# A change to a kernel

A Trainium2 kernel in raw Bass. Each change is traced through the code before it is run; then its result is given, and at the end why.

## The inputs

From the reference program:

~~~python
D_MODEL = 1024
BATCH = 1
SEQ = 512
DEPTH = 2
GRID_W = 64
CTX_LEN = 256
EPS = 1e-6
F32 = jnp.float32
N_EVEN = (DEPTH + 1) // 2
N_ODD = DEPTH // 2
SSD_HEADS = 16
SSD_HEAD_DIM = 64
SSD_INNER = SSD_HEADS * SSD_HEAD_DIM
SSD_GROUPS = 2
SSD_R = SSD_HEADS // SSD_GROUPS
SSD_STATE = 128
SSD_BC = SSD_GROUPS * SSD_STATE
SSD_CHUNK = 128
DT_MIN = 1e-3
DT_MAX = 1e-1
MLSTM_HEADS = 4
MLSTM_QK_DIM = 128
MLSTM_V_DIM = 256
MLSTM_QK = MLSTM_HEADS * MLSTM_QK_DIM
MLSTM_INNER = MLSTM_HEADS * MLSTM_V_DIM
MLSTM_CHUNK = 128
CONV_K = 3
CONV_CH = SSD_INNER + 2 * SSD_BC + 2 * MLSTM_QK
CONV_SPLITS = (SSD_INNER, SSD_BC, SSD_BC, MLSTM_QK, MLSTM_QK)
EVEN_SPLITS = (CONV_CH, SSD_INNER, MLSTM_INNER, MLSTM_INNER, 2 * SSD_HEADS, 2 * MLSTM_HEADS, 2 * MLSTM_HEADS)
EVEN_PROJ = sum(EVEN_SPLITS)
EVEN_MIX = SSD_INNER + MLSTM_INNER
ATT_HEAD_DIM = 64
SWA_HEADS = 8
SWA_KV_HEADS = 2
DENSE_HEADS = 8
DENSE_KV_HEADS = 2
WINDOW = 128
BLOCK = 128
ROPE_THETA = 10000.0
N_GROUPS = 4
~~~

The reference program's inputs, by name, type and shape:

~~~text
x: float32 [1, 512, 1024]
c: float32 [1, 1024]
ctx: float32 [1, 256, 1024]
c_ctx: float32 [1024]
ada_w: float32 [2, 1024, 6144]
ada_b: float32 [2, 6144]
norm1_w: float32 [2, 1024]
norm2_w: float32 [2, 1024]
ev_w_in: float32 [1, 1024, 5680]
ev_conv_w: float32 [1, 3, 2560]
ev_conv_b: float32 [1, 2560]
ev_dt_bias: float32 [1, 2, 16]
ev_a_log: float32 [1, 2, 16]
ev_d_skip: float32 [1, 16]
ev_ssd_norm_w: float32 [1, 1024]
ev_ig_bias: float32 [1, 2, 4]
ev_fg_bias: float32 [1, 2, 4]
ev_mlstm_norm_w: float32 [1, 1024]
ev_w_out: float32 [1, 2048, 1024]
od_w_in: float32 [1, 1024, 1536]
od_sink: float32 [1, 8]
od_q_norm_w: float32 [1, 64]
od_k_norm_w: float32 [1, 64]
od_w_out: float32 [1, 1024, 1024]
moe_w_group: float32 [2, 1024, 4]
moe_w_expert: float32 [2, 1024, 16]
moe_w_gate: float32 [2, 4, 4, 1024, 256]
moe_w_up: float32 [2, 4, 4, 1024, 256]
moe_w_down: float32 [2, 4, 4, 256, 1024]
final_norm_w: float32 [1024]
~~~

## The kernel

This version passes the check below. Parts that the changes do not touch are left out, as marked.

~~~python
from contextlib import ExitStack
import numpy as np
import concourse.bass as bass
from concourse import mybir
from concourse.alu_op_type import AluOpType as ALU
F32 = mybir.dt.float32
BF16 = mybir.dt.bfloat16
I32 = mybir.dt.int32
ACT = mybir.ActivationFunctionType
AX = mybir.AxisListType
P = 128
D = 1024
KD = D // P
DEPTH = 2
CTX, SEQ = 256, 512
TOK = CTX + SEQ
NT = TOK // P
CT = CTX // P
EPS = 1e-6
BANK = 512
SSD_HEADS, SSD_P, SSD_GROUPS, SSD_STATE = 16, 64, 2, 128
ML_HEADS, ML_QK, ML_V = 4, 128, 256
# ... lines 23 to 27 left out
NDT, NML = 2 * SSD_HEADS, 2 * ML_HEADS
# ... lines 29 to 31 left out
def wait_alone(eng, sem, value, passed):
    eng.wait_ge(sem, value)
    eng.sem_inc(passed, 1)
# ... lines 35 to 47 left out
class Kit:
# ... lines 49 to 67 left out
    def keep(self, name, shape, dt=F32):
        return self.stack.enter_context(self.nc.sbuf_tensor(name, shape, dt))
def phase_adaln(kit):
# ... lines 71 to 73 left out
    with ExitStack() as st:
# ... lines 75 to 78 left out
        bias = sb("ada_bias", [2, DEPTH * W6])
        rows = sb("ada_rows", [2, DEPTH * W6])
        ring = sb("ada_ring", [P, RING, KD, BANK])
        pt = st.enter_context(nc.psum_tensor("ada_pt", [P, BANK], F32))
        ps = [st.enter_context(nc.psum_tensor(f"ada_ps{s}", [P, BANK], F32)) for s in range(RING)]
# ... lines 84 to 92 left out
        def _(sp):
# ... lines 94 to 98 left out
            sp.dma_start(bias[:, :], A["ada_b"].rearrange("l n -> (l n)").partition_broadcast(2)).then_inc(c_loaded, 16)
# ... lines 100 to 108 left out
        def _(act):
# ... lines 110 to 112 left out
            nc.scalar.copy(ccol[:, :], pt[:, 0:16]).then_inc(ccol_ready, 1)
        @block.tensor
        def _(pe):
# ... lines 116 to 119 left out
            nc.tensor.transpose(pt[:, 0:16], csil[:, :], consts[0:16, 0:16]).then_inc(col_done, 1)
# ... lines 121 to 144 left out
def phase_columns(kit):
    nc, A, consts = kit.nc, kit.A, kit.consts
    with ExitStack() as st:
# ... lines 148 to 150 left out
        rows_loaded, turned, cols_ready, scaled = (kit.sem(x) for x in ("prow_loaded", "col_turned", "cols_ready", "scaled"))
# ... lines 152 to 172 left out
        def _(dve):
            dve.wait_ge(turned, 1)
            nc.vector.tensor_copy(kit.pcol[:, :], pp[:, 0:NCOL]).then_inc(cols_ready, 1)
            nc.vector.tensor_copy(kit.mcol[:, :, :, :, :].rearrange("p a b c k -> p (a b c k)"),
                                  pp[:, 128:192]).then_inc(cols_ready, 1)
            dve.wait_ge(cols_ready, 2)
# ... lines 179 to 183 left out
def phase_norm_in(kit, layer, sources):
    nc, consts, aT = kit.nc, kit.consts, kit.aT
    with ExitStack() as st:
# ... lines 187 to 189 left out
        ps = [st.enter_context(nc.psum_tensor(f"ni{layer}_ps{j}", [P, KD, P], F32)) for j in range(2)]
# ... lines 191 to 194 left out
        groups, before = [], 0
# ... lines 196 to 206 left out
        def _(act):
            act.sem_inc(x_free, 1)
            act.sem_inc(x_free, 1)
            for src, tile0, pairs, cond, base in groups:
                with act.Fori(0, pairs) as i:
# ... lines 212 to 214 left out
                    for j in range(2):
# ... lines 216 to 218 left out
                        nc.scalar.activation(xn[:, j, :], x[:, j, :], ACT.Copy, scale=rs[:, j, 1:2]).then_inc(xn_ready, 1)
                        act.wait_ge(xn_ready, i * 2 + (base + j + 1))
                        act.sem_inc(x_free, 1)
                    for j in range(2):
                        act.wait_ge(turned, i * 2 + (base + j + 1))
                        for k in range(KD // 2):
                            last = nc.scalar.activation(aT[:, k, bass.ds(i * 256 + (tile0 + j) * P, P)], ps[j][:, k, :], ACT.Identity,
                                                        scale=kit.scale1[:, cond, layer, k:k + 1],
                                                        bias=kit.mcol[:, cond, layer, 0, k:k + 1])
# ... lines 228 to 256 left out
def host_consts():
# ... lines 258 to 270 left out
    c[:, C_FWD + 3] = r >= ML_HEADS
    return c
def phase_in_even(kit):
# ... lines 274 to 281 left out
    with ExitStack() as st:
# ... lines 283 to 292 left out
        sc = {n: sb("s" + n, [NDT, w]) for n, w in (("bias", 1), ("alog", 1), ("na", 1), ("tot", NT), ("cd", NT))}
# ... lines 294 to 302 left out
        S = lambda n: kit.sem("ie_" + n)
# ... lines 304 to 326 left out
        def zvo_out(eng, copy, parity):
            with eng.Fori(0, ZITER) as i:
                for n in range(parity, 2 * NT, 2):
# ... lines 330 to 332 left out
                    copy(stage[s][:, :], pu[s // 2][:, parity * BANK:(parity + 1) * BANK]).then_inc(z_taken[s], 1)
        def gates(dve, V, ch):
            TT, TS, STT, SCAN = V.tensor_tensor, V.tensor_scalar, V.scalar_tensor_tensor, V.tensor_tensor_scan
# ... lines 336 to 338 left out
            def pick(dst, f, b, mf, mb):
                ch(TS(dst, f, mf, None, ALU.mult))
                ch(STT(dst, b, mb, dst, ALU.mult, ALU.add))
# ... lines 342 to 344 left out
            ch(TS(r["x"][:, :], r["x"][:, :], sc["bias"][:, :], None, ALU.add))
            ch(TS(g["i"][:, :], g["i"][:, :], gc["ib"][:, :], None, ALU.add))
            ch(TS(g["x"][:, :], g["x"][:, :], gc["fb"][:, :], None, ALU.add))
            STT(r["e"][:, :], r["x"][:, :], -1.0, r["x"][:, :], ALU.mult, ALU.min)
            STT(g["e"][:, :], g["x"][:, :], -1.0, g["x"][:, :], ALU.mult, ALU.min).then_inc(act_needs, 1)
# ... lines 350 to 363 left out
            ch(STT(r["dt"][:, :], r["x"][:, :], 0.0, r["ln"][:, :], ALU.max, ALU.add))
            ch(TS(r["da"][:, :], r["dt"][:, :], sc["na"][:, :], -1.0, ALU.mult, ALU.mult))
            ch(STT(g["lf"][:, :], g["x"][:, :], 0.0, g["ln"][:, :], ALU.min, ALU.subtract))
# ... lines 367 to 387 left out
            ch(TT(g["M"][:, :], g["mm"][:, :], g["b"][:, :], ALU.subtract))
            ch(TT(g["g"][:, :], g["i"][:, :], g["b"][:, :], ALU.subtract))
            pick(gc["end"][:, :], g["M"][:, P - 1:TOK:P], g["M"][:, 0:TOK:P], fwd8, bwd8)
            ch(TT(chunks(r["f"]), sc["tot"][:, :].unsqueeze(2).to_broadcast([NDT, NT, P]), chunks(r["ac"]), ALU.subtract))
            ch(TT(chunks(g["bf"]), gc["min"][:, :].unsqueeze(2).to_broadcast([NML, NT, P]), chunks(g["M"]), ALU.subtract))
            ch(TT(chunks(g["bb"]), chunks(g["g"]), gc["end"][:, :].unsqueeze(2).to_broadcast([NML, NT, P]), ALU.subtract))
            ch(TT(gc["end2"][:, :], gc["min"][:, :], gc["end"][:, :], ALU.subtract))
# ... lines 395 to 403 left out
        def _(sp):
            small = [(sc["bias"][:, :], A["ev_dt_bias"].rearrange("a d h -> (a d h)")), (sc["alog"][:, :], A["ev_a_log"].rearrange("a d h -> (a d h)")),
# ... lines 406 to 416 left out
            with sp.Fori(1, ITER) as i:
# ... lines 418 to 420 left out
                sp.dma_start(y_rows[:, bass.ds((i - 1) * SHARE, SHARE), :], zeros[:, :].unsqueeze(1).to_broadcast([P, SHARE, D])).then_inc(y_cleared, 16)
# ... lines 422 to 536 left out
        def _(act):
            with act.Fori(0, ITER) as i:
                for h in range(2):
                    for t in range(2):
                        c = i * 4 + 2 * h + t
                        act.wait_ge(u_ready, c + 1)
                        nc.scalar.activation(y[h][t][:, :], pu[t][:, 0:TOK], ACT.Identity, scale=pcol[:, bass.ds(c + (COL_W + NCH), 1)],
                                             bias=pcol[:, bass.ds(c + COL_B, 1)]).then_inc(y_begun, 1)
# ... lines 545 to 551 left out
            for n, (dst, src, func, scale) in enumerate(((r["e"], r["e"], ACT.Exp, 1.0), (g["e"], g["e"], ACT.Exp, 1.0), (sc["na"], sc["alog"], ACT.Exp, 1.0),
                                                         (r["ln"], r["w"], ACT.Ln, 1.0), (g["ln"], g["w"], ACT.Ln, 1.0))):
                act.wait_ge(act_needs, 1 if n < 3 else 2)
                nc.scalar.activation(dst[:, :], src[:, :], func, scale=scale).then_inc(act_gave, 1)
            act.wait_ge(act_needs, 3)
            nc.scalar.activation(packS[64:96, :], r["ac"][:, :], ACT.Exp)
            nc.scalar.activation(r["f"][:, :], r["f"][:, :], ACT.Exp)
            nc.scalar.activation(sc["cd"][:, :], sc["tot"][:, :], ACT.Exp)
            nc.scalar.activation(packM[32:40, :], g["bf"][:, :], ACT.Exp)
            nc.scalar.activation(g["bb"][:, :], g["bb"][:, :], ACT.Exp)
            nc.scalar.activation(packM[96:104, :], g["mm"][:, :], ACT.Exp, scale=-1.0)
            nc.scalar.activation(gc["sd"][:, :], gc["end2"][:, :], ACT.Exp).then_inc(act_gave, 1)
            for s in (0, 2):
                act.sem_inc(z_taken[s], 1)
            zvo_out(act, nc.scalar.copy, 0)
            act.wait_ge(packs_turned, 1)
            nc.scalar.copy(kit.tokM[:, :, :].rearrange("p t c -> p (t c)"), px[1][:, :, :, :].rearrange("p a b c -> p (a b c)")[:, 0:NT * P])
        @block.vector
        def _(dve):
# ... lines 571 to 611 left out
            for s in (1, 3):
                dve.sem_inc(z_taken[s], 1)
            zvo_out(dve, V.tensor_copy, 1)
            dve.wait_ge(packs_turned, 1)
            V.tensor_copy(kit.tokS[:, :, :].rearrange("p t c -> p (t c)"), px[0][:, :, :, :].rearrange("p a b c -> p (a b c)")[:, 0:NT * P])
def phase_recurrent(kit):
    nc, consts = kit.nc, kit.consts
    HD, MV = SSD_HEADS * SSD_P, ML_HEADS * ML_V
    NV1 = ML_V + 1
    feat_v = kit.feat[8:NCH, :, :].rearrange("c p t -> p c t")
    with ExitStack() as st:
        sb = lambda n, s, d=F32: st.enter_context(nc.sbuf_tensor(f"rc_{n}", s, d))
        two = lambda n, s: [sb(f"{n}{d}", s) for d in range(2)]
        ps = lambda n, s: st.enter_context(nc.psum_tensor(f"rc_{n}", s, F32))
        bcq = two("bcq", [P, 12, P])
        xb = two("xb", [P, HD + SSD_GROUPS * SSD_STATE])
        kt = two("kt", [P, ML_HEADS, ML_QK])
# ... lines 629 to 635 stand in the diff
        hst, hcd = two("hst", [P, SSD_HEADS, SSD_P]), sb("hcd", [P, SSD_HEADS, SSD_P])
        cst = two("cst", [P, ML_HEADS, NV1])
        cdb, sdb, sdc = sb("cdb", [P, NDT, NT]), sb("sdb", [P, NML, NT]), sb("sdc", [P, ML_HEADS])
        den = sb("den", [P, 2, ML_HEADS])
        ps_cb, ps_qk = ps("ps_cb", [P, BANK]), ps("ps_qk", [P, BANK])
        ps_y, ps_o, ps_n = ps("ps_y", [P, HD]), ps("ps_o", [P, HD]), ps("ps_n", [P, MV])
# ... lines 642 to 649 stand in the diff
        scores_taken, mt_ready, pt_ready, yoff_taken, yo_ready, num_taken, ho_ready, h_ready, c_ready = (
            S(n) for n in ("scores_taken", "mt_ready", "pt_ready", "yoff_taken", "yo_ready", "num_taken", "ho_ready", "h_ready", "c_ready"))
        chain_v = S("chain_v")
        block = st.enter_context(nc.Block())
        SEGMENTS = ((0, CT, CT - 1), (CT, NT, NT + CT - 1))
        def spare(turn):
            return 1 if turn == SEGMENTS[0][2] else 2
        def steps(eng, body):
            for start, end, turn in SEGMENTS:
                with eng.Fori(start, end) as i:
                    for d in range(2):
                        body(i, d, i if d == 0 else turn - i, turn)
        @block.sync
        def _(sp):
            sp.dma_start(cdb[:, :, :], kit.cd_rows.partition_broadcast(P)).then_inc(decays_loaded, 16)
            sp.dma_start(sdb[:, :, :], kit.sd_rows.partition_broadcast(P)).then_inc(decays_loaded, 16)
            def load(i, d, T, turn):
                wait_alone(sp, slot_free[d], i + 1, passed)
                rows = bass.ds(T * P, P)
                for dst, src in ((mt[d][:, :, :], kit.ac_rows[16 * d:16 * d + 16, rows].partition_broadcast(P)),
                                 (pt[d][:, :, :], kit.M_rows[4 * d:4 * d + 4, rows].partition_broadcast(P)),
# ... lines 671 to 673 left out
                                 (v1[d][:, :, 0:ML_V], kit.zvo[rows, D:2 * D].rearrange("p (h v) -> p h v", v=ML_V))):
                    sp.dma_start(dst, src).then_inc(loaded[d], 16)
            steps(sp, load)
        @block.gpsimd
        def _(pool):
            G = nc.gpsimd
            for d in range(2):
                G.memset(v1[d][:, :, ML_V:NV1], 1.0)
                G.memset(hst[d][:, :, :], 0.0)
                G.memset(cst[d][:, :, :], 0.0)
                G.memset(yo[d][:, :, :], 0.0)
                G.memset(ho[d][:, :, :], 0.0)
            G.memset(kit.yacc[:, :, :], 0.0)
            G.memset(kit.hacc[:, :, :], 0.0).then_inc(begun, 1)
            pool.wait_ge(begun, 1)
            pool.sem_inc(added, 1)
            pool.wait_ge(decays_loaded, 32)
            def add_up(n, d, T, count):
                wait_alone(pool, yo_ready, n + 1, passed)
                G.tensor_tensor(kit.yacc[:, bass.ds(T, 1), :].rearrange("p a x -> p (a x)"), kit.yacc[:, bass.ds(T, 1), :].rearrange("p a x -> p (a x)"),
                                yo[d][:, :, :].rearrange("p h x -> p (h x)"), ALU.add)
                pool.wait_ge(ho_ready, n + 1)
                G.tensor_tensor(kit.hacc[:, bass.ds(T, 1), :].rearrange("p a x -> p (a x)"), kit.hacc[:, bass.ds(T, 1), :].rearrange("p a x -> p (a x)"),
                                ho[d][:, :, :].rearrange("p h x -> p (h x)"), ALU.add).then_inc(added, 1)
                wait_alone(pool, added, count, passed)
            def step(i, d, T, turn):
# ... lines 700 to 710 stand in the diff
                    last = G.tensor_tensor(dst[d][:, :, :], xs, cols, ALU.mult)
                last.then_inc(x_ready, 1)
                G.tensor_tensor(kw[d][:, :, :], kt[d][:, :, :], colM[d][:, 64 + 4 * d:68 + 4 * d].unsqueeze(2).to_broadcast([P, ML_HEADS, ML_QK]),
                                ALU.mult).then_inc(kw_ready, 1)
                if d == 0:
                    add_up(n, 1, turn + 1 - i, n + spare(turn) + 1)
                else:
                    add_up(n, 0, i, n + spare(turn) + 1)
                wait_alone(pool, h_ready, n + 1, passed)
                G.tensor_tensor(hcd[:, :, :], hst[d][:, :, :], cdb[:, 16 * d:16 * d + 16, bass.ds(T, 1)].to_broadcast([P, SSD_HEADS, SSD_P]),
                                ALU.mult).then_inc(hcd_ready, 1)
            for start, end, turn in SEGMENTS:
                with pool.Fori(start, end) as i:
                    for d in range(2):
                        step(i, d, i if d == 0 else turn - i, turn)
                add_up(2 * end, 1, turn + 1 - end, 2 * end + spare(turn) + 1)
        @block.scalar
# ... lines 728 to 736 stand in the diff
                    last = nc.scalar.activation(inter[d][:, h, :], ps_n[:, h * ML_V:(h + 1) * ML_V], ACT.Copy,
                                                scale=colM[d][:, 32 + 4 * d + h:33 + 4 * d + h])
                last.then_inc(inter_ready, 1)
            steps(act, step)
        @block.tensor
        def _(pe):
            MM = nc.tensor.matmul
            for d in range(2):
                pe.sem_inc(slot_free[d], 1)
            pe.wait_ge(begun, 1)
# ... lines 747 to 764 stand in the diff
                    last = MM(ps_y[:, h * SSD_P:(h + 1) * SSD_P], mt[d][:, h, :], xdt[d][:, h, :], start=True, stop=True)
                last.then_inc(ydiag_ready, 1)
                pe.wait_ge(pt_ready, n + 1)
                pe.wait_ge(inter_ready, n + 1)
                for h in range(ML_HEADS):
                    MM(ps_n[:, h * ML_V:(h + 1) * ML_V], pt[d][:, h, :], v1[d][:, h, 0:ML_V], start=True, stop=True)
                for h in range(ML_HEADS):
                    MM(ps_cb[:, h:h + 1], bcq[d][:, 4 + h, :], cst[d][:, h, ML_V:NV1], start=True, stop=True)
                    last = MM(ps_cb[:, 4 + h:5 + h], pt[d][:, h, :], v1[d][:, h, ML_V:NV1], start=True, stop=True)
                last.then_inc(num_ready, 1)
                pe.wait_ge(yoff_taken, n + 1)
                for g in range(SSD_GROUPS):
                    last = MM(ps_o[:, g * BANK:(g + 1) * BANK], xb[d][:, HD + g * P:HD + (g + 1) * P], xde[d][:, g * 8:g * 8 + 8, :], start=True, stop=True)
                last.then_inc(hloc_ready, 1)
                pe.wait_ge(kw_ready, n + 1)
                pe.wait_ge(yo_ready, n + 2)
                for h in range(ML_HEADS):
                    MM(ps_y[:, h * ML_V:(h + 1) * ML_V], kw[d][:, h, :], v1[d][:, h, 0:ML_V], start=True, stop=True)
                for h in range(ML_HEADS):
                    last = MM(ps_qk[:, h:h + 1], kw[d][:, h, :], v1[d][:, h, ML_V:NV1], start=True, stop=True)
                last.then_inc(cloc_ready, 1)
                pe.wait_ge(cloc_ready, n + 1)
                pe.sem_inc(slot_free[d], 1)
            steps(pe, step)
        @block.vector
        def _(dve):
            V = nc.vector
            TT, STT = V.tensor_tensor, V.scalar_tensor_tensor
# ... lines 793 to 799 stand in the diff
            def step(i, d, T, turn):
# ... lines 801 to 806 stand in the diff
                dve.wait_ge(scores_ready, n + 1)
                ch(TT(cbm[d][:, :, :], ps_cb[:, 0:SSD_GROUPS * P].rearrange("p (g l) -> p g l", l=P), mask.unsqueeze(1).to_broadcast([P, SSD_GROUPS, P]), ALU.mult))
                ch(STT(qkm[d][:, :, :], ps_qk[:, :].rearrange("p (h l) -> p h l", l=P), float(ML_QK) ** -0.5,
# ... lines 810 to 818 stand in the diff
                   colS[d][:, 64 + 16 * d:80 + 16 * d].unsqueeze(2).to_broadcast([P, SSD_HEADS, SSD_P]), ALU.mult).then_inc(yoff_taken, 1)
                dve.wait_ge(yoff_taken, n + 1)
                dve.wait_ge(ydiag_ready, n + 1)
                TT(yo[d][:, :, :], yo[d][:, :, :], ps_y[:, :].rearrange("p (h x) -> p h x", x=SSD_P), ALU.add).then_inc(yo_ready, 1)
                dve.wait_ge(num_ready, n + 1)
                ch(TT(den[:, 0, :], ps_cb[:, 0:4], colM[d][:, 32 + 4 * d:36 + 4 * d], ALU.mult))
                ch(TT(den[:, 0, :], den[:, 0, :], ps_cb[:, 4:8], ALU.add))
                ch(STT(den[:, 1, :], den[:, 0, :], -1.0, den[:, 0, :], ALU.mult, ALU.max))
                ch(TT(den[:, 1, :], den[:, 1, :], colM[d][:, 96 + 4 * d:100 + 4 * d], ALU.max))
                ch(V.reciprocal(den[:, 0, :], den[:, 1, :]))
                ch(TT(ho[d][:, :, :], ps_n[:, :].rearrange("p (h x) -> p h x", x=ML_V), inter[d][:, :, :], ALU.add))
                dve.sem_inc(num_taken, 1)
                TT(ho[d][:, :, :], ho[d][:, :, :], den[:, 0, :].unsqueeze(2).to_broadcast([P, ML_HEADS, ML_V]), ALU.mult).then_inc(ho_ready, 1)
                dve.wait_ge(hloc_ready, n + 1)
# ... lines 833 to 843 stand in the diff
                    ch.enter(i - start, 2 * LINKS)
                    for d in range(2):
                        step(i, d, i if d == 0 else turn - i, turn)
                    ch.leave(end - start)
def phase_out(kit, layer, sources, w_out, K, h_out):
    nc, A, consts = kit.nc, kit.A, kit.consts
    even = layer == 0
    NG_S, NG_M = SSD_GROUPS, ML_HEADS
    W_S, W_M = D // NG_S, D // NG_M
    base_mod = layer * 6 * D
    with ExitStack() as st:
        sb = lambda n, s, d=F32: st.enter_context(nc.sbuf_tensor(f"po{layer}_{n}", s, d))
        ps = lambda n, s: st.enter_context(nc.psum_tensor(f"po{layer}_{n}", s, F32))
        w = sb("w", [P, K, D])
        gate, sc2, sh2 = ([sb(f"{n}{s}", [P, D]) for s in range(len(sources))] for n in ("gate", "sc2", "sh2"))
        w2 = sb("w2", [P, D])
        h = [sb(f"h{j}", [P, D]) for j in range(2)]
        yT, n1, mix = sb("yT", [P, K, P]), sb("n1", [P, D]), sb("mix", [P, K * P])
# ... lines 862 to 866 left out
        if even:
            xs, zo, dsk = sb("xs", [P, D]), sb("zo", [P, 2, D]), sb("dsk", [P, SSD_HEADS])
        ps_t = ps("ps_t", [P, K, P])
        ps_y = ps("ps_y", [P, D])
        ps_r = ps("ps_r", [P, BANK])
        S = lambda n: kit.sem(f"po{layer}_" + n)
        passed = S("passed")
# ... lines 874 to 877 left out
        turned, yT_act, yT_dve, y_ready, gated, h_ready, sq_ready, r2_half, r2_ready, n_ready, tm_ready, t_ready = (
            S(n) for n in ("turned", "yT_act", "yT_dve", "y_ready", "gated", "h_ready", "sq_ready", "r2_half", "r2_ready", "n_ready", "tm_ready", "t_ready"))
# ... lines 880 to 886 left out
        groups, before = [], 0
# ... lines 888 to 923 left out
        def _(pool):
            G = nc.gpsimd
# ... lines 926 to 928 left out
            def step(T, n, m, j, src, t, s):
                yrow = src_y[:, bass.ds(T, 1), :].rearrange("p a x -> p (a x)")
                if even:
                    pool.wait_ge(in_loaded, n * 48 + 48)
                    G.tensor_tensor(xs[:, :].rearrange("p (h x) -> p h x", x=SSD_P), xs[:, :].rearrange("p (h x) -> p h x", x=SSD_P),
                                    dsk[:, :].unsqueeze(2).to_broadcast([P, SSD_HEADS, SSD_P]), ALU.mult).then_inc(skip_ready, 1)
                    pool.wait_ge(skip_ready, n * 2 + 1)
                    G.tensor_tensor(yrow, yrow, xs[:, :], ALU.add).then_inc(skip_ready, 1)
                pool.wait_ge(h_loaded[j], m * 16 + 16)
                pool.wait_ge(gated, n + 1)
                G.tensor_tensor(h[j][:, :], h[j][:, :], n1[:, :], ALU.add).then_inc(h_ready, 1)
                pool.wait_ge(h_ready, n + 1)
# ... lines 941 to 943 left out
                G.tensor_tensor(n1[:, :], n1[:, :], sc2[s][:, :], ALU.mult).then_inc(tm_ready, 1)
                wait_alone(pool, t_ready, n + 1, passed)
# ... lines 946 to 951 left out
        def _(act):
            ACTV = nc.scalar.activation
            if even:
                act.sem_inc(in_free, 1)
                act.wait_ge(w_loaded, 32)
                for k in range(K // 2):
                    last = ACTV(w[:, k, :], w[:, k, :], ACT.Copy, scale=kit.pcol[:, COL_SSD + k:COL_SSD + k + 1])
                last.then_inc(w_ready, 1)
            def step(T, n, m, j, src, t, s):
# ... lines 961 to 977 left out
                nc.scalar.copy(yT[:, 0:K // 2, :], ps_t[:, 0:K // 2, :]).then_inc(yT_act, 1)
                act.wait_ge(h_ready, n + 1)
# ... lines 980 to 985 left out
                ACTV(n1[:, :], h[j][:, :], ACT.Copy, scale=r2[:, 0:1]).then_inc(n_ready, 1)
            tiles_of(act, step)
            for n in range(count):
                act.wait_ge(t_turned, n + 1)
                nc.scalar.copy(tT[:, 0:KD, :], ps_t[:, 0:KD, :]).then_inc(tT_ready, 1)
        @block.vector
        def _(dve):
            V = nc.vector
            TT, TS, STT = V.tensor_tensor, V.tensor_scalar, V.scalar_tensor_tensor
# ... lines 995 to 997 left out
            for s in range(len(groups)):
                STT(sc2[s][:, :], sc2[s][:, :], 1.0, w2[:, :], ALU.add, ALU.mult).then_inc(s2_ready, 1)
# ... lines 1000 to 1004 left out
            def step(T, n, m, j, src, t, s):
                yrow = src_y[:, bass.ds(T, 1), :].rearrange("p a x -> p (a x)")
                if even:
# ... lines 1008 to 1018 left out
                    for g in range(NG_M):
                        cols = slice(g * W_M, (g + 1) * W_M)
                        last = STT(hrow[:, cols], hrow[:, cols], rs[:, 2 + g:3 + g], zo[:, 1, cols], ALU.mult, ALU.mult)
                    ch(last)
                    dve.sem_inc(in_free, 1)
                    wait_alone(dve, mix_free, n + 1, passed)
                    V.tensor_copy(mix[:, 0:D], yrow)
                    V.tensor_copy(mix[:, D:2 * D], hrow).then_inc(mix_ready, 1)
                else:
                    wait_alone(dve, mix_free, n + 1, passed)
# ... lines 1029 to 1032 left out
                TT(n1[:, :], ps_y[:, :], gate[s][:, :], ALU.mult).then_inc(gated, 1)
# ... lines 1034 to 1049 left out
        def _(pe):
            pe.sem_inc(mix_free, 1)
            pe.wait_ge(w_ready, 2) if even else pe.wait_ge(w_loaded, 32)
            def step(T, n, m, j, src, t, s):
# ... lines 1054 to 1061 left out
                for c in range(2):
                    for k in range(K):
                        last = nc.tensor.matmul(ps_y[:, c * BANK:(c + 1) * BANK], yT[:, k, :], w[:, k, c * BANK:(c + 1) * BANK],
# ... lines 1065 to 1093 left out
def phase_route(kit, layer, tile0, N):
    nc, consts = kit.nc, kit.consts
    with ExitStack() as st:
# ... lines 1097 to 1114 left out
        S = lambda n: kit.sem(f"rt{layer}_" + n)
# ... lines 1116 to 1137 left out
        def _(act):
            act.wait_ge(exp_asked, 1)
            nc.scalar.activation(ex[:, :, :], ex[:, :, :], ACT.Exp).then_inc(exp_given, 1)
            act.wait_ge(exp_asked, 2)
            nc.scalar.activation(e2[:, :, :], e2[:, :, :], ACT.Exp).then_inc(exp_given, 1)
# ... lines 1143 to 1155 left out
        def _(dve):
            V = nc.vector
            TT, TS, STT, RED = V.tensor_tensor, V.tensor_scalar, V.scalar_tensor_tensor, V.tensor_reduce
# ... lines 1159 to 1164 left out
            def first_of(oh, x, m):
                ch(TT(tie[:, :, :], x, m[:, :, :].to_broadcast([P, N, 4]), ALU.is_equal))
                ch(TT(tie[:, :, :], tie[:, :, :], tab[:, R_TIE:R_TIE + 4].unsqueeze(1).to_broadcast([P, N, 4]), ALU.mult))
                ch(RED(tot[:, :, 0], tie[:, :, :], AX.X, ALU.max))
                ch(TT(oh[:, :, :], tie[:, :, :], tot[:, :, :].to_broadcast([P, N, 4]), ALU.is_equal))
            ch(RED(top[:, :, 0], gl, AX.X, ALU.max))
            first_of(ohg, gl, top)
            ch(TT(ex[:, :, :], gl, top[:, :, :].to_broadcast([P, N, 4]), ALU.subtract))
            dve.sem_inc(exp_asked, 1)
            ch(TT(prod[:, :, :, :], el.rearrange("p n (g j) -> p n g j", j=4), ohg[:, :, :].unsqueeze(3).to_broadcast([P, N, 4, 4]), ALU.mult))
# ... lines 1175 to 1177 left out
            ch(STT(rest[:, :, :], oh1[:, :, :], NEG, sel[:, :, :], ALU.mult, ALU.add))
            ch(RED(m2[:, :, 0], rest[:, :, :], AX.X, ALU.max))
            first_of(oh2, rest[:, :, :], m2)
            ch(TT(e2[:, :, :], m2[:, :, :], m1[:, :, :], ALU.subtract))
            dve.sem_inc(exp_asked, 1)
            for a, oh in enumerate((oh1, oh2)):
                ch(TT(full[a][:, :, :].rearrange("p n (g j) -> p n g j", j=4), ohg[:, :, :].unsqueeze(3).to_broadcast([P, N, 4, 4]),
                      oh[:, :, :].unsqueeze(2).to_broadcast([P, N, 4, 4]), ALU.mult))
# ... lines 1186 to 1194 left out
            ch(TT(over[:, :, :], cnt[:, :].unsqueeze(2).to_broadcast([P, NEXP, NT]), tab[:, R_THR:R_THR + NT].unsqueeze(1).to_broadcast([P, NEXP, NT]), ALU.is_gt))
            ch(RED(nch[:, :], over[:, :, :], AX.X, ALU.add))
            ch(V.tensor_tensor_scan(end[:, :], ones16[:, :], nch[:, :], 0.0, ALU.mult, ALU.add))
            ch(TT(base[:, :], end[:, :], nch[:, :], ALU.subtract))
            ch(TS(base[:, :], base[:, :], float(P), None, ALU.mult))
            ch(TT(slots[:, :, :], ps_rank[:, 0:N * NEXP].rearrange("p (n e) -> p n e", e=NEXP), base[:, :].unsqueeze(1).to_broadcast([P, N, NEXP]), ALU.add))
# ... lines 1201 to 1216 left out
def phase_experts(kit, layer, N):
    nc, A, consts = kit.nc, kit.A, kit.consts
    pairs_max = (N * P * 2 + NEXP * (P - 1)) // P // 2 + 1
    with ExitStack() as st:
        sb = lambda n, s, d=F32: st.enter_context(nc.sbuf_tensor(f"ex{layer}_{n}", s, d))
        ps = lambda n, s: st.enter_context(nc.psum_tensor(f"ex{layer}_{n}", s, F32))
        two = lambda n, s, d=F32: [sb(f"{n}{j}", s, d) for j in range(2)]
# ... lines 1224 to 1228 left out
        S = lambda n: kit.sem(f"ex{layer}_" + n)
        passed = S("passed")
# ... lines 1231 to 1249 left out
        def _(pool):
            def gather(c, s, m):
                pool.wait_ge(x_free[s], m)
                nc.gpsimd.tensor_copy(idx[s][:, :], kit.slots_in[:, bass.ds(c, 1)]).then_inc(idx_ready, 1)
                wait_alone(pool, idx_ready, c + 1, passed)
# ... lines 1255 to 1306 left out
        def _(act):
# ... lines 1308 to 1311 left out
            def take_x(c, s):
                act.wait_ge(x_turned, c + 1)
                nc.scalar.copy(xT[s][:, 0:KD // 2, :], ps_x[:, 0:KD // 2, :]).then_inc(xT_act, 1)
            take_x(0, 0)
            with act.Fori(0, pairs(act)) as i:
                for s in range(2):
# ... lines 1318 to 1323 left out
                    nc.scalar.copy(y[s][:, 0:BANK], ps_d[:, 0:BANK]).then_inc(y_act, 1)
# ... lines 1325 to 1351 left out
def phase_combine(kit, layer, h_in, h_out, sources, final):
    nc, A, consts = kit.nc, kit.A, kit.consts
    with ExitStack() as st:
        sb = lambda n, s, d=F32: st.enter_context(nc.sbuf_tensor(f"cb{layer}_{n}", s, d))
        two = lambda n, s, d=F32: [sb(f"{n}{j}", s, d) for j in range(2)]
# ... lines 1357 to 1362 left out
        ps = [st.enter_context(nc.psum_tensor(f"cb{layer}_ps{j}", [P, KD, P], F32)) for j in range(2)]
        S = lambda n: kit.sem(f"cb{layer}_" + n)
        passed = S("passed")
        rows_loaded, x_loaded, y_loaded, h_stored, o_stored = S("rows_loaded"), *([S(f"{n}{j}") for j in range(2)] for n in ("x_loaded", "y_loaded", "h_stored", "o_stored"))
        x_free, idx_ready, h_ready, sq_ready, r_half, rs_ready, xn_ready, turned, act_out, dve_out, read = (
            S(n) for n in ("x_free", "idx_ready", "h_ready", "sq_ready", "r_half", "rs_ready", "xn_ready", "turned", "act_out", "dve_out", "read"))
        chain_v = S("chain_v")
        groups, before = [], 0
# ... lines 1371 to 1397 left out
        def _(pool):
# ... lines 1399 to 1401 left out
            def step(T, n, m, j, cond, s):
                pool.wait_ge(x_free, n + 1)
                nc.gpsimd.tensor_copy(idx[j][:, :], kit.pos[:, bass.ds(n, 1), :].rearrange("p a b -> p (a b)")).then_inc(idx_ready, 1)
                wait_alone(pool, idx_ready, n + 1, passed)
# ... lines 1406 to 1408 left out
            def finish(T, n, m, j, cond, s):
# ... lines 1410 to 1413 left out
                else:
                    pool.wait_ge(h_ready, n + 1)
# ... lines 1416 to 1425 left out
        def _(act):
            ACTV = nc.scalar.activation
            def step(T, n, m, j, cond, s):
                act.wait_ge(h_ready, n + 1)
# ... lines 1430 to 1432 left out
                if not final:
                    act.wait_ge(rs_ready, n + 1)
                    ACTV(xn[j][:, :], x[j][:, :], ACT.Copy, scale=rs[:, j:j + 1]).then_inc(xn_ready, 1)
                    act.wait_ge(turned, n + 1)
                    for k in range(KD // 2):
                        last = ACTV(kit.aT[:, k, bass.ds(T * P, P)], ps[j][:, k, :], ACT.Identity, scale=kit.scale1[:, cond, 1, k:k + 1],
                                    bias=kit.mcol[:, cond, 1, 0, k:k + 1])
# ... lines 1440 to 1442 left out
        def _(dve):
            V = nc.vector
            TT, TS, STT = V.tensor_tensor, V.tensor_scalar, V.scalar_tensor_tensor
            ch = Chain(dve, chain_v)
            dve.wait_ge(rows_loaded, 16 * (len(groups) + (1 if final else 0)))
            def step(T, n, m, j, cond, s):
# ... lines 1449 to 1454 left out
                TT(x[j][:, :], x[j][:, :], ya[j][:, :], ALU.add).then_inc(h_ready, 1)
# ... lines 1456 to 1458 left out
                if final:
                    dve.wait_ge(rs_ready, n + 1)
                    STT(xn[j][:, :], x[j][:, :], rs[:, j:j + 1], fw[:, :], ALU.mult, ALU.mult).then_inc(xn_ready, 1)
# ... lines 1462 to 1477 left out
HD, HEADS, KVH = 64, 8, 2
# ... lines 1479 to 1490 left out
def phase_in_odd(kit):
    nc, A, consts, aT, proj, qT, kT = kit.nc, kit.A, kit.consts, kit.aT, kit.proj, kit.qT, kit.kT
    with ExitStack() as st:
        sb = lambda n, s, d=F32: st.enter_context(nc.sbuf_tensor(f"io_{n}", s, d))
        ps = lambda n, s: st.enter_context(nc.psum_tensor(f"io_{n}", s, F32))
# ... lines 1496 to 1505 left out
        S = lambda n: kit.sem("io_" + n)
# ... lines 1507 to 1515 left out
        def _(sp):
# ... lines 1517 to 1520 left out
            sp.dma_start(wn[:, 0:HEADS, :], A["od_q_norm_w"].rearrange("a d -> (a d)").partition_broadcast(P).unsqueeze(1).to_broadcast([P, HEADS, HD])).then_inc(small_loaded, 16)
            sp.dma_start(wn[:, HEADS:NR, :], A["od_k_norm_w"].rearrange("a d -> (a d)").partition_broadcast(P).unsqueeze(1).to_broadcast([P, KVH, HD])).then_inc(small_loaded, 16)
# ... lines 1523 to 1565 left out
        def _(act):
            for T in range(NT):
                act.wait_ge(done[KV], T + 1)
                nc.scalar.copy(proj[:, T, :].rearrange("p (a n) -> p a n", a=2)[:, :, 512:768], ps_w[KV][:, :].rearrange("p (a n) -> p a n", a=2)).then_inc(taken[KV], 1)
                if T >= CT:
                    for c, at in ((QS, 0), (QD, HALF_W)):
                        act.wait_ge(done[c], T - CT + 1)
                        nc.scalar.copy(proj[:, T, at:at + 512], ps_w[c][:, :]).then_inc(taken[c], 1)
# ... lines 1574 to 1576 left out
                if T > CT:
                    act.wait_ge(q_turned, T - CT)
                    nc.scalar.copy(qT[:, T - 1 - CT, :, :], ps_q[:, :, :]).then_inc(q_taken, 1)
            act.wait_ge(q_turned, NT - CT)
            nc.scalar.copy(qT[:, NT - 1 - CT, :, :], ps_q[:, :, :]).then_inc(q_taken, 1)
        @block.vector
        def _(dve):
            V = nc.vector
            TT, TS = V.tensor_tensor, V.tensor_scalar
# ... lines 1586 to 1629 left out
def phase_attention(kit):
# ... lines 1631 to 1636 left out
    with ExitStack() as st:
        sb = lambda n, s, d=F32: st.enter_context(nc.sbuf_tensor(f"at_{n}", s, d))
        ps = lambda n, s: st.enter_context(nc.psum_tensor(f"at_{n}", s, F32))
# ... lines 1640 to 1648 left out
        S = lambda n: kit.sem("at_" + n)
# ... lines 1650 to 1662 left out
        def _(pool):
            G = nc.gpsimd
            G.memset(mask[:, :, :], 0.0).then_inc(mask_ready, 1)
# ... lines 1666 to 1672 left out
            with pool.Fori(0, NQ) as i:
                pool.wait_ge(q_used, i + 1)
                G.tensor_copy(kwin[:, :], kT[:, 0, bass.ds(i * P + P, 3 * P)])
                G.tensor_copy(qs[:, :, :].rearrange("p g q -> p (g q)"), qT[:, bass.ds(i, 1), :, :].rearrange("p a g q -> p (a g q)")).then_inc(q_ready, 1)
# ... lines 1677 to 1729 left out
        def _(act):
# ... lines 1731 to 1744 left out
            def copy(i, g):
                n = i * NG + g
                for u in range(2):
                    act.wait_ge(t_ready, n * 4 + u * 2 + 1)
                    bank = BANKS[u * 2]
                    nc.scalar.copy(pT[g % 2][u][:, 0:3 * P], ps_t[bank][:, 0:3 * P]).then_inc(t_act, 1)
# ... lines 1751 to 1757 left out
        def _(dve):
            V = nc.vector
            TT, TS = V.tensor_tensor, V.tensor_scalar
# ... lines 1761 to 1779 left out
            def copy(i, g, u):
                kind, j = GROUPS[g]
                n = i * NG + g
                dve.wait_ge(t_ready, n * 4 + u * 2 + 2)
                w = len(tiles(kind, 1)) * P
                V.tensor_copy(pT[g % 2][u][:, 3 * P:3 * P + w], ps_t[BANKS[u * 2 + 1]][:, 0:w]).then_inc(t_dve, 1)
            def normalise(i, g):
# ... lines 1787 to 1794 left out
                TT(dst, ps_o[:, 0:2 * HD].rearrange("p (u x) -> p u x", u=2), rec[:, b, :].unsqueeze(2).to_broadcast([P, 2, HD]), ALU.mult).then_inc(o_taken, 1)
# ... lines 1796 to 1806 left out
def program(nc, A, out):
    with ExitStack() as stack:
        kit = Kit(nc, A, out, stack)
        kit.mod = kit.dram("mod", [2, DEPTH * 6 * D])
        kit.feat, kit.tokc, kit.zvo = kit.dram("feat", [NCH, P, TOK]), kit.dram("tokc", [TOK, CONV_CH]), kit.dram("zvo", [TOK, ZVO])
        kit.ac_rows, kit.M_rows = kit.dram("ac_rows", [NDT, TOK]), kit.dram("M_rows", [NML, TOK])
        kit.cd_rows, kit.sd_rows = kit.dram("cd_rows", [NDT, NT]), kit.dram("sd_rows", [NML, NT])
        kit.h_mid, kit.h_next, kit.t = (kit.dram(n, [TOK, D]) for n in ("h_mid", "h_next", "t"))
        kit.y, kit.slot_tok = kit.dram("y", [MAXCH * P, D]), kit.dram("slot_tok", [NCK * P, 1], I32)
        kit.logits, kit.wts = kit.keep("logits", [P, NT, 20]), kit.keep("wts", [P, NT, 2])
        kit.pos, kit.plan = kit.keep("pos", [P, NT, 2], I32), kit.keep("plan", [P, NCK + 1], I32)
        kit.slots_in = kit.keep("slots_in", [P, NCK], I32)
        def hold(scope, name, shape):
            return scope.enter_context(nc.sbuf_tensor(name, shape, F32))
# ... lines 1821 to 1867 left out
~~~

## The check

Each version is built for the chip and then run in the instruction-level simulator with its race detector on. The run must end, and the outputs must be finite and agree with the reference within bounds. A version can fail by a data race, a semaphore race, a deadlock, NaN or inf, wrong values, a read of memory that it has not written, or a refusal by the build. The simulator fills memory that was never written with NaN and refuses most reads of bytes that still belong to an earlier tile.

## Change 1, to the kernel above

~~~diff
--- before.py
+++ after.py
@@ -629,7 +629,7 @@
         v1 = two("v1", [P, ML_HEADS, NV1])
         mt = two("mt", [P, SSD_HEADS, P])
         pt = two("pt", [P, ML_HEADS, P])
-        colS, colM = two("colS", [P, P]), two("colM", [P, P])
+        colS, colM, colN = two("colS", [P, P]), two("colM", [P, P]), two("colN", [P, SSD_HEADS])
         xdt, xde, kw = two("xdt", [P, SSD_HEADS, SSD_P]), two("xde", [P, SSD_HEADS, SSD_P]), two("kw", [P, ML_HEADS, ML_QK])
         cbm, qkm = two("cbm", [P, SSD_GROUPS, P]), two("qkm", [P, ML_HEADS, P])
         yo, ho, inter = two("yo", [P, SSD_HEADS, SSD_P]), two("ho", [P, ML_HEADS, ML_V]), two("inter", [P, ML_HEADS, ML_V])
@@ -642,8 +642,9 @@
         S = lambda n: kit.sem("rc_" + n)
         passed = S("passed")
         loaded, slot_free = [S(f"loaded{d}") for d in range(2)], [S(f"slot_free{d}") for d in range(2)]
-        decays_loaded, begun, cols_ready, seg_ready, x_ready, kw_ready, hcd_ready, added = (
-            S(n) for n in ("decays_loaded", "begun", "cols_ready", "seg_ready", "x_ready", "kw_ready", "hcd_ready", "added"))
+        decays_loaded, begun, cols_ready, x_ready, kw_ready, hcd_ready, added = (
+            S(n) for n in ("decays_loaded", "begun", "cols_ready", "x_ready", "kw_ready", "hcd_ready", "added"))
+        nv_ready = S("nv_ready")
         exp_ready, pexp_ready, inter_ready = S("exp_ready"), S("pexp_ready"), S("inter_ready")
         scores_ready, yoff_ready, qc_ready, ydiag_ready, num_ready, hloc_ready, cloc_ready, step_done = (
             S(n) for n in ("scores_ready", "yoff_ready", "qc_ready", "ydiag_ready", "num_ready", "hloc_ready", "cloc_ready", "step_done"))
@@ -700,11 +701,6 @@
                 n = i * 2 + d
                 wait_alone(pool, loaded[d], i * 96 + 96, passed)
                 wait_alone(pool, cols_ready, n + 1, passed)
-                for h in range(SSD_HEADS):
-                    G.tensor_scalar(mt[d][:, h, :], mt[d][:, h, :], colS[d][:, 32 + 16 * d + h:33 + 16 * d + h], 0.0, ALU.subtract, ALU.min)
-                for h in range(ML_HEADS):
-                    last = G.tensor_scalar(pt[d][:, h, :], pt[d][:, h, :], colM[d][:, 4 * d + h:4 * d + h + 1], 0.0, ALU.subtract, ALU.max)
-                last.then_inc(seg_ready, 1)
                 xs = xb[d][:, 0:HD].rearrange("p (h x) -> p h x", x=SSD_P)
                 for dst, c in ((xdt, 0), (xde, 96)):
                     cols = colS[d][:, c + 16 * d:c + 16 * d + 16].unsqueeze(2).to_broadcast([P, SSD_HEADS, SSD_P])
@@ -728,9 +724,14 @@
         def _(act):
             def step(i, d, T, turn):
                 n = i * 2 + d
-                act.wait_ge(seg_ready, n + 1)
-                nc.scalar.activation(mt[d][:, :, :], mt[d][:, :, :], ACT.Exp).then_inc(exp_ready, 1)
-                nc.scalar.activation(pt[d][:, :, :], pt[d][:, :, :], ACT.Exp, scale=-1.0).then_inc(pexp_ready, 1)
+                act.wait_ge(loaded[d], i * 96 + 96)
+                act.wait_ge(cols_ready, n + 1)
+                for h in range(SSD_HEADS):
+                    last = nc.scalar.activation(mt[d][:, h, :], mt[d][:, h, :], ACT.Exp, bias=colN[d][:, h:h + 1])
+                last.then_inc(exp_ready, 1)
+                for h in range(ML_HEADS):
+                    last = nc.scalar.activation(pt[d][:, h, :], pt[d][:, h, :], ACT.Exp, scale=-1.0, bias=colM[d][:, 4 * d + h:4 * d + h + 1])
+                last.then_inc(pexp_ready, 1)
                 act.wait_ge(qc_ready, n + 1)
                 act.wait_ge(num_taken, n + 1)
                 for h in range(ML_HEADS):
@@ -747,18 +748,20 @@
             def step(i, d, T, turn):
                 n = i * 2 + d
                 pe.wait_ge(loaded[d], i * 96 + 96)
-                pe.wait_ge(c_ready, n + 1)
+                pe.wait_ge(nv_ready, n + 1)
                 for g in range(SSD_GROUPS):
                     MM(ps_cb[:, g * P:(g + 1) * P], bcq[d][:, g, :], bcq[d][:, 2 + g, :], start=True, stop=True)
                 for h in range(ML_HEADS):
                     last = MM(ps_qk[:, h * P:(h + 1) * P], bcq[d][:, 8 + h, :], bcq[d][:, 4 + h, :], start=True, stop=True)
                 last.then_inc(scores_ready, 1)
+                pe.wait_ge(h_ready, n + 1)
                 for g in range(SSD_GROUPS):
                     last = MM(ps_o[:, g * BANK:(g + 1) * BANK], bcq[d][:, 2 + g, :], hst[d][:, g * 8:g * 8 + 8, :], start=True, stop=True)
                 last.then_inc(yoff_ready, 1)
                 for h in range(ML_HEADS):
                     last = MM(ps_n[:, h * ML_V:(h + 1) * ML_V], bcq[d][:, 4 + h, :], cst[d][:, h, 0:ML_V], start=True, stop=True)
                 last.then_inc(qc_ready, 1)
+                pe.wait_ge(c_ready, n + 1)
                 pe.wait_ge(mt_ready, n + 1)
                 pe.wait_ge(x_ready, n + 1)
                 for h in range(SSD_HEADS):
@@ -793,7 +796,7 @@
             ch = Chain(dve, chain_v)
             dve.wait_ge(begun, 1)
             dve.wait_ge(decays_loaded, 32)
-            for s, k in ((c_ready, 1), (yo_ready, 1), (ho_ready, 1), (h_ready, 1), (num_taken, 2)):
+            for s, k in ((c_ready, 1), (nv_ready, 1), (yo_ready, 1), (ho_ready, 1), (h_ready, 1), (num_taken, 2)):
                 for _n in range(k):
                     dve.sem_inc(s, 1)
             LINKS = 10
@@ -801,6 +804,7 @@
                 n = i * 2 + d
                 wait_alone(dve, loaded[d], i * 96 + 96, passed)
                 V.tensor_copy(colS[d][:, :], kit.tokS[:, bass.ds(T, 1), :].rearrange("p a c -> p (a c)"))
+                V.tensor_scalar(colN[d][:, :], kit.tokS[:, bass.ds(T, 1), 32 + 16 * d:48 + 16 * d].rearrange("p a c -> p (a c)"), -1.0, 0.0, ALU.mult, ALU.add)
                 V.tensor_copy(colM[d][:, :], kit.tokM[:, bass.ds(T, 1), :].rearrange("p a c -> p (a c)")).then_inc(cols_ready, 1)
                 ch(V.tensor_copy(sdc[:, :], sdb[:, 4 * d:4 * d + 4, bass.ds(T, 1)].rearrange("p h a -> p (h a)")))
                 mask = consts[:, C_GE:C_GE + P] if d == 0 else consts[:, C_LE:C_LE + P]
@@ -810,9 +814,11 @@
                        mask.unsqueeze(1).to_broadcast([P, ML_HEADS, P]), ALU.mult, ALU.mult))
                 dve.wait_ge(exp_ready, n + 1)
                 four = mt[d][:, :, :].rearrange("p (g r) l -> p g r l", g=SSD_GROUPS)
-                TT(four, four, cbm[d][:, :, :].unsqueeze(2).to_broadcast([P, SSD_GROUPS, 8, P]), ALU.mult).then_inc(mt_ready, 1)
+                for g in range(SSD_GROUPS):
+                    last = STT(four[:, g], four[:, g], 1.0, cbm[d][:, g, :].unsqueeze(1).to_broadcast([P, 8, P]), ALU.min, ALU.mult)
+                last.then_inc(mt_ready, 1)
                 dve.wait_ge(pexp_ready, n + 1)
-                TT(pt[d][:, :, :], pt[d][:, :, :], qkm[d][:, :, :], ALU.mult).then_inc(pt_ready, 1)
+                STT(pt[d][:, :, :], pt[d][:, :, :], 1.0, qkm[d][:, :, :], ALU.min, ALU.mult).then_inc(pt_ready, 1)
                 dve.wait_ge(yoff_ready, n + 1)
                 dve.wait_ge(added, n + spare(turn))
                 TT(yo[d][:, :, :], ps_o[:, :].rearrange("p (h x) -> p h x", x=SSD_P),
@@ -833,11 +839,12 @@
                 dve.wait_ge(hcd_ready, n + 1)
                 TT(hst[d][:, :, :], hcd[:, :, :], ps_o[:, :].rearrange("p (h x) -> p h x", x=SSD_P), ALU.add).then_inc(h_ready, 1)
                 dve.wait_ge(cloc_ready, n + 1)
-                for h in range(ML_HEADS):
-                    STT(cst[d][:, h, 0:ML_V], cst[d][:, h, 0:ML_V], sdc[:, h:h + 1], ps_y[:, h * ML_V:(h + 1) * ML_V], ALU.mult, ALU.add)
                 nv = cst[d][:, :, ML_V:NV1].rearrange("p h a -> p (h a)")
                 ch(TT(nv, nv, sdc[:, :], ALU.mult))
-                TT(nv, nv, ps_qk[:, 0:4], ALU.add).then_inc(c_ready, 1)
+                TT(nv, nv, ps_qk[:, 0:4], ALU.add).then_inc(nv_ready, 1)
+                for h in range(ML_HEADS):
+                    last = STT(cst[d][:, h, 0:ML_V], cst[d][:, h, 0:ML_V], sdc[:, h:h + 1], ps_y[:, h * ML_V:(h + 1) * ML_V], ALU.mult, ALU.add)
+                last.then_inc(c_ready, 1)
                 wait_alone(dve, c_ready, n + 2, passed)
             for start, end, turn in SEGMENTS:
                 with dve.Fori(start, end) as i:
~~~

### Trace

1. The diff, in its order.
- Buffers: `colN` is added, two tensors of [P, 16] fp32.
- Semaphores: `seg_ready` goes and `nv_ready` comes.
- Pool: 20 `tensor_scalar` instructions on `mt`/`pt` go, with the `seg_ready` increment.
- ScalarE: 16 Exp on `mt[d]` with bias `colN`, and 4 Exp on `pt[d]` with scale -1 and bias `colM`. It waits on `loaded[d]` and `cols_ready`.
- TensorE: the wait at the top becomes `nv_ready`. `h_ready` is waited before `ps_o`, and `c_ready` only before `ps_y`.
- VectorE setup: `nv_ready` gets one initial increment.
- VectorE step: `colN` is written, and `mt` and `pt` are clamped with `ALU.min` 1.0 and multiplied.
- VectorE tail: the `nv` updates come before the four `cst` STTs.

2. Algebra of `mt`. Before, it was exp(min(mt - colS, 0)). Now it is min(exp(mt - colS), 1), with `colN` = -colS from columns 32+16d to 48+16d, the same columns that Pool used. For d = 1, h = 15 the old column was 63, and the new slice 48:64 ends there. Since exp is monotone and exp(0) = 1, the two are equal. For `pt`, exp(-max(pt - c, 0)) equals min(exp(-pt + c), 1). The bias is added after scaling, since the Trainium skill's "ScalarE: Activation LUTs" gives func(scale * in + bias). The sign of `colM` is right.

3. Who writes `colN` before ScalarE reads it? VectorE issues colS copy, `colN`, then the colM copy with `.then_inc(cols_ready, 1)`. ScalarE waits `cols_ready >= n + 1`. `colN` carries no increment, but neither does the older colS copy, and what matters is that VectorE is a strict FIFO whose later copy ends after the pipe of the earlier one drains. Overwrite at n+2: VectorE passed `dve.wait_ge(exp_ready, n + 1)` and the `pexp_ready` wait in step n, so all 20 bias reads are over. This closes.

4. Is `mt[d]` loaded and free? `loaded[d]` rises by 6 × 16 = 96 a trip, so i = 0 waits 96, i = 1 waits 192 and i = 5 waits 576, all full counts. The next load waits for `slot_free[d]`, which TensorE increments after `mt_ready` and `pt_ready`, hence after both Exps. ScalarE cannot run ahead, because `cols_ready` n+2 comes from VectorE's next step.

5. Pool without its block. `xdt`, `xde`, `kw` of slot d are overwritten after `loaded[d]`, which follows TensorE's step n-2 through `cloc_ready` and `slot_free[d]`. The printed code has no remaining wait on `seg_ready`. `add_up` is unchanged, and `x_ready`/`kw_ready` still have one increment a step. Nothing hangs here.

6. TensorE's early scores, n = 0: `nv_ready` is 1 from setup, and the wait is 1. At n = 1 the value 2 comes from step 0. At the last step, n = 11, value 12 comes from step 10. Does the write of `ps_cb`/`ps_qk` meet an old read? In step n-1 VectorE reads `ps_cb` for `den` earlier, with chained waits, and the last reader of `ps_qk` is `TT(nv, nv, ps_qk[:, 0:4], ALU.add).then_inc(nv_ready, 1)`. The wait covers exactly that. The STTs that may still run read `ps_y`, other banks: [P, 1024] fp32 is two whole banks.

7. `ps_o`: its last reader is the `hst` update, which increments `h_ready`. At n the wait is n+1, the initial 1 plus n updates. This closes, and `hst[d]` itself dates from step n-2.

8. `ps_n` and `cst[d]` are now touched before `c_ready` n+1. Can TensorE read a half-updated `cst`? At n = 2, d = 0, step 1 may still be updating `cst[1]`, while the matmul reads `cst[0]`. Step 0's update was followed by `wait_alone(dve, c_ready, n + 2, passed)` with value 2, before VectorE began step 1 and so before `nv_ready` reached 3. The read is ordered. The same holds across the segment boundary, n = 3 to 4, since d still alternates. `ps_n` was read by ScalarE before `inter_ready`, which TensorE waited for in n-1, and by the VectorE `ho` add before `num_taken`, earlier than `nv`. No bank conflict.

9. `ps_y` diagonal writes: `pe.wait_ge(c_ready, n + 1)` stands before them, and the last STT reading `ps_y` carries that increment. The normaliser matmul reads the `nv` column after this wait too.

10. Semaphore ordering. `nv_ready`, `h_ready` and `c_ready` each have one incrementing engine. Step n's increments need `hloc_ready` or `cloc_ready` of step n, which TensorE gives after its own waits of step n. The increment of `cols_ready` for n+1 follows `exp_ready` of n. No wait can be met by a foreign increment. Cycle check: TensorE step n needs only step n-1 of VectorE for these three, so no loop forms.

11. The chain: `LINKS = 10`. The `ch` calls are sdc 1, cbm and qkm 2, den 4, reciprocal 1, ho 1, nv 1, total 10, unchanged. The second `nv` TT follows the chained first. The `cst` STTs touch other columns, and `c_ready` on the last STT covers the TT in front of it in VectorE's in-order queue before the next trip.

12. Legality. `four[:, g]` is [P, 8, P] and the broadcast of `cbm[d][:, g, :]` is [P, 8, P]. The biases are fp32 [P, 1] in SBUF. The `colN` source is [P, 1, 16], flattened over a dimension of size 1. `sdb[...]` is flattened over a size-1 dimension with other strides as well, so merging such a dimension is accepted at least on the inner side. VectorE inputs start at partition 0. SBUF grows 128 bytes.

13. Range. The clamp now follows Exp. Where the mask is 0, mt - colS is positive: a sum of dt·A over up to 127 tokens. fp32 exp overflows past about 88, which takes a mean dt·A near 0.7. `DT_MAX` is 0.1, so A near 7 or more at the top of dt would reach it. The values of `ev_a_log` are not printed. If inf appears in `mt`, does it spread? `ALU.min` with 1.0 turns it to 1 before the multiply with the mask's 0, so no inf × 0 arises. The same holds for `pt`. Outputs stay right. Only a check that objects to an intermediate inf would fail, and the run's stated condition is on the outputs, though the failure list also names inf on the way. This stays open.

14. Weighing. The orders, counts and bank uses all close. The riskiest new access is TensorE's read of `cst[d]` ahead of `c_ready`, closed by `wait_alone(dve, c_ready, n + 2, passed)` of step n-2. The one open matter is an intermediate inf from Exp before the clamp, dependent on unprinted inputs. The forecast is a pass, with inf on the way as the main alternative.

Verdict before the run: it passes the check (chance of passing: 64 in 100).

### Result

The version produced NaN or inf.

~~~text
NonfiniteError: dt.float32@rc_mt0_set:[[2048, 128], [1, 128]]_acted has 612 nonfinite elements, 3.7353515625%
~~~

## Trying a fix

Step 13 found it. `rc_mt0_set` is `mt[0]`, whose row pitch is 2048; the [128, 128] write is one head's Exp. 612 of 16384 results, 3.7353515625%, are nonfinite before `ALU.min`. The clamp must precede Exp; `pt`, which shares the slip, needs it too.

~~~diff
--- before.py
+++ after.py
@@ -647,6 +647,6 @@
         nv_ready = S("nv_ready")
         exp_ready, pexp_ready, inter_ready = S("exp_ready"), S("pexp_ready"), S("inter_ready")
-        scores_ready, yoff_ready, qc_ready, ydiag_ready, num_ready, hloc_ready, cloc_ready, step_done = (
-            S(n) for n in ("scores_ready", "yoff_ready", "qc_ready", "ydiag_ready", "num_ready", "hloc_ready", "cloc_ready", "step_done"))
+        scores_ready, yoff_ready, qc_ready, ydiag_ready, num_ready, hloc_ready, cloc_ready, seg_ready = (
+            S(n) for n in ("scores_ready", "yoff_ready", "qc_ready", "ydiag_ready", "num_ready", "hloc_ready", "cloc_ready", "seg_ready"))
         scores_taken, mt_ready, pt_ready, yoff_taken, yo_ready, num_taken, ho_ready, h_ready, c_ready = (
             S(n) for n in ("scores_taken", "mt_ready", "pt_ready", "yoff_taken", "yo_ready", "num_taken", "ho_ready", "h_ready", "c_ready"))
@@ -725,6 +725,5 @@
             def step(i, d, T, turn):
                 n = i * 2 + d
-                act.wait_ge(loaded[d], i * 96 + 96)
-                act.wait_ge(cols_ready, n + 1)
+                act.wait_ge(seg_ready, n + 1)
                 for h in range(SSD_HEADS):
                     last = nc.scalar.activation(mt[d][:, h, :], mt[d][:, h, :], ACT.Exp, bias=colN[d][:, h:h + 1])
@@ -807,4 +806,7 @@
                 V.tensor_scalar(colN[d][:, :], kit.tokS[:, bass.ds(T, 1), 32 + 16 * d:48 + 16 * d].rearrange("p a c -> p (a c)"), -1.0, 0.0, ALU.mult, ALU.add)
                 V.tensor_copy(colM[d][:, :], kit.tokM[:, bass.ds(T, 1), :].rearrange("p a c -> p (a c)")).then_inc(cols_ready, 1)
+                dve.wait_ge(cols_ready, n + 1)
+                TT(mt[d][:, :, :], mt[d][:, :, :], colS[d][:, 32 + 16 * d:48 + 16 * d].unsqueeze(2).to_broadcast([P, SSD_HEADS, P]), ALU.min)
+                TT(pt[d][:, :, :], pt[d][:, :, :], colM[d][:, 4 * d:4 * d + 4].unsqueeze(2).to_broadcast([P, ML_HEADS, P]), ALU.max).then_inc(seg_ready, 1)
                 ch(V.tensor_copy(sdc[:, :], sdb[:, 4 * d:4 * d + 4, bass.ds(T, 1)].rearrange("p h a -> p (h a)")))
                 mask = consts[:, C_GE:C_GE + P] if d == 0 else consts[:, C_LE:C_LE + P]
~~~

min(mt, c) - c equals min(mt - c, 0), and c - max(pt, c) is never positive, so both Exps stay at about 1 or below. VectorE waits for its column copies, and ScalarE waits for the clamps through `seg_ready`, one increment a step. That semaphore takes the place of `step_done`, unused in this phase's printed code, so the count holds and `LINKS` is untouched. The main risk is an ordering fault in TensorE's earlier matmuls, which the first fault may have hidden. Chance of passing: 85 in 100.

The patched version passed the check.

The run confirms that with both clamps ahead of Exp the version passes; no run tested either clamp alone, so it is not shown that `pt` needed one, and the patched version was not run on a chip. The patch cures the fault and keeps the bias on ScalarE and TensorE's earlier scores. Exp now also waits for two more VectorE instructions. The later `ALU.min` with 1.0 stays, though hardly needed.

## Why change 1 failed

The deciding rule comes from the message and the check: a ScalarE activation's result must be finite, even if a later clamp would absorb it. Before change 1, Pool ran `tensor_scalar(... 0.0, ALU.subtract, ALU.min)` on `mt`, and the `ALU.max` form on `pt`, so neither Exp saw a positive argument.

On a chip the later `ALU.min` should turn inf into 1.0 before the multiply by the masked scores, so likely only the checker objects. This was not run.

The trace in hindsight. Step 13 reached the right place and then stepped back: "Only a check that objects to an intermediate inf would fail". Step 14 turned that into a forecast of a pass. Step 13 also said that the failure list "also names inf on the way". The printed list says only "NaN or inf", without saying where. It stands apart from the condition that the outputs be finite, so it should have weighed against a pass.

Step 13 also treated `DT_MAX` as a ceiling: "A near 7 or more at the top of dt would reach it". The printed `ch(STT(r["dt"][:, :], r["x"][:, :], 0.0, r["ln"][:, :], ALU.max, ALU.add))` adds ln to max(x, 0) and shows no upper limit, so dt need not stay below 0.1. The exact decays depend on inputs that are not printed, but the removed `ALU.min` at 0.0 was the only bound on the argument of the `mt` Exp in the printed lines.

Step 2's equality holds for the final value only, and should have been checked for the intermediate one too. The failing run stopped at its error and did not test all of steps 3 to 10. The patched version keeps the TensorE waits and the VectorE tail of steps 6 to 9 as change 1 left them, and it passed. ScalarE's waits in steps 3 and 4 were replaced by one on `seg_ready`, so the passing run did not test them.

To carry over. When a clamp moves from before an Exp to after it, bound the Exp's unclamped argument over all elements, including those a mask later zeroes. If nothing printed keeps it below about 88 in fp32, this checker may stop at the Exp's own output, whatever a later clamp does.
